# A change to a kernel

A Trainium2 kernel in raw Bass. Each change is traced through the code before it is run; then its result is given, and at the end why.

## The inputs

From the reference program:

~~~python
D_MODEL = 1024
BATCH = 1
SEQ = 256
DEPTH = 2
N_EVEN = (DEPTH + 1) // 2
N_ODD = DEPTH // 2
DN_ALPHA = (2.0 * DEPTH) ** 0.25
DN_BETA = (8.0 * DEPTH) ** -0.25
LN_EPS = 1e-5
NEG = -1e30
Q_BLOCK = 128
GM_WIDTH = D_MODEL // 2
GM_GROUPS = 4
GM_GROUP_DIM = GM_WIDTH // GM_GROUPS
GM_CHUNK = 128
MLA_HEADS = 8
MLA_NOPE = 64
MLA_ROPE = 32
MLA_V = 64
MLA_Q_RANK = D_MODEL // 4
MLA_KV_RANK = D_MODEL // 8
ROPE_BASE = 10000.0
AB_IN = 2 * GM_WIDTH + MLA_Q_RANK + MLA_KV_RANK + MLA_ROPE
AB_MIX = GM_WIDTH + MLA_HEADS * MLA_V
AB_SPLITS = (GM_WIDTH, 2 * GM_WIDTH, 2 * GM_WIDTH + MLA_Q_RANK,
             2 * GM_WIDTH + MLA_Q_RANK + MLA_KV_RANK)
NSA_HEADS = 16
NSA_GROUPS = 2
NSA_HPG = NSA_HEADS // NSA_GROUPS
NSA_DH = 64
NSA_CMP_LEN = 32
NSA_CMP_STRIDE = 16
NSA_CMP_HIDDEN = 256
NSA_SEL_LEN = 64
NSA_TOPK = 8
NSA_SEL_QBLOCK = 64
NSA_WINDOW = 512
NSA_BRANCHES = 3
NSA_KV = NSA_GROUPS * NSA_DH
C_MIX = NSA_HEADS * NSA_DH
NSA_FORCE = 1e4
MOE_GROUPS = 4
def setup_inputs(seed=0):
    out = dict(first_inputs(seed))
    for name, value in second_inputs(seed + 1).items():
        if name != "x":
            out[name + "_2"] = value
    return out
def setup_inputs(seed=0):
    import zlib
    import numpy as np
    out = dict(_drawn_inputs(seed))
    spreads = {}
    factors = {'ab_gm_ln_b': 7.038,
     'ab_mla_q_norm': 5.566,
     'ab_mla_kv_norm': 3.625,
     'c_cmp_pos': 3.972,
     'c_gate_b': 5.108,
     'moe_b_rg': 5.027,
     'moe_b_re': 5.488,
     'norm_mix_2': 7.652,
     'norm_ffn_2': 3.483,
     'attn_q_norm_2': 8.0,
     'attn_k_norm_2': 8.0,
     'moe_b_rg_2': 7.678,
     'moe_b_re_2': 6.547,
     'final_norm_2': 2.834}
    for name, (base, spread) in spreads.items():
        noise = np.random.default_rng([zlib.crc32(name.encode()), seed]).standard_normal(out[name].shape)
        drawn = base * np.exp(spread * noise) if base else spread * noise
        out[name] = __import__('jax').numpy.asarray(drawn.astype(out[name].dtype))
    for name, factor in factors.items():
        out[name] = (out[name] * factor).astype(out[name].dtype)
    return out
~~~

## The kernel

This version passes the check below. Parts that the changes do not touch are left out, as marked.

~~~python
from contextlib import ExitStack
import numpy as np
import concourse.bass as bass
from concourse import mybir
F32 = mybir.dt.float32
I32 = mybir.dt.int32
ALU = mybir.AluOpType
ACT = mybir.ActivationFunctionType
AX = mybir.AxisListType
P = 128
D = 1024
TOK = 256
TT = TOK // P
KC = D // P
NEG = -1e30
RING = 6
SLOT = 4096
FILL = 32
NG, EPG = 4, 8
NE = NG * EPG
CAP = 32
SIDE = P // CAP
ROUNDS = NE // SIDE
MAXPASS = TOK // CAP
# ... lines 25 to 27 left out
XSLOTS = 2
# ... lines 29 to 35 stand in the diff
        self.slot0 = 0
        self.moe = 0
        self.xt = 0
        self.h = 0
        self.ln = 0
# ... lines 41 to 47 left out
def build_model(nc, a, out, plan):
    with ExitStack() as ctx:
        def sb(name, shape, dt=F32):
            return ctx.enter_context(nc.sbuf_tensor(name, shape, dt))
        def sem(name):
            return ctx.enter_context(nc.semaphore(name))
        ring = sb("ring", [P, RING, SLOT])
        X = sb("X", [P, TT, D])
        XT = sb("XT", [P, KC, TOK])
        HM = sb("HM", [P, TT, D])
# ... lines 58 to 60 left out
        work = sb("work", [P, 11300])
        wr = sb("wr", [P, KC, 4 + NE])
        br = sb("br", [P, 4 + NE])
        ident = sb("ident", [P, P])
# ... lines 65 to 71 stand in the diff
        stat = sb("stat", [P, 64])
        half = sb("half", [P, 64])
        extra_f = sb("extra_f", [P, 4])
        extra_i = sb("extra_i", [1, 4, 2], I32)
        acc = ctx.enter_context(nc.psum_tensor("acc", [P, TT, D], F32))
        pa = ctx.enter_context(nc.psum_tensor("pa", [P, 2, 512], F32))
        pb = ctx.enter_context(nc.psum_tensor("pb", [P, 2, 512], F32))
        x_loaded = sem("x_loaded")
        consts = sem("consts")
        full = [sem(f"slot{i}_full") for i in range(RING)]
        freed = sem("slot_freed")
# ... lines 83 to 87 left out
        poo = sem("pool_step")
# ... lines 89 to 93 left out
        small = sem("small_loaded")
        out_done = sem("out_done")
        phase_done = sem("phase_done")
        S = {}
# ... lines 98 to 115 left out
        def bc(v, shape):
            return v.to_broadcast(shape)
        class Area:
            def __init__(self, t):
                self.t, self.at = t, 0
            def take(self, *shape, rows=P):
                n = 1
                for s in shape:
                    n *= s
                v = self.t[0:rows, self.at:self.at + n]
                self.at += n
                assert self.at <= self.t.shape[1], (self.at, self.t.shape)
                if len(shape) == 1:
                    return v
                names = " ".join(f"d{i}" for i in range(len(shape)))
                return v.rearrange(f"p ({names}) -> p {names}", **{f"d{i}": s for i, s in enumerate(shape) if i})
# ... lines 132 to 211 left out
        area = Area(work)
# ... lines 213 to 461 left out
        def moe_other(eng, ph, body, last=False):
# ... lines 463 to 472 left out
            base = eng.value_load(extra_i[0:1, ph.moe, 1:2], min_val=0, max_val=4 * (MAXPASS - 1))
# ... lines 474 to 485 left out
        def tables_pool(pool, link):
            g = nc.gpsimd
            g.memset(ones[:, :], 1.0).then_inc(consts, 1)
            g.memset(zeros[:, :], 0.0).then_inc(consts, 1)
            g.memset(half[:, :], -0.5).then_inc(consts, 1)
            link(g.memset(ident[:, :], 0.0))
            g.affine_select(out=ident[:, :], in_=ident[:, :], compare_op=ALU.not_equal, fill=1.0, base=0,
                            pattern=[[-1, P]], channel_multiplier=1).then_inc(consts, 1)
            link(g.memset(before[:, :], 1.0))
# ... lines 495 to 503 stand in the diff
            link(g.tensor_scalar(thresh[:, :], thresh[:, :], 1.0, float(CAP), ALU.add, ALU.mult))
            g.memset(extra_f[:, :], 0.0).then_inc(consts, 1)
        area = Area(work)
# ... lines 507 to 513 left out
        MODC = 6 * D // 512
# ... lines 515 to 518 left out
        def stream_sync(sp, w, q0, n, kk, width):
            for i in range(n):
                dst = ring[:, (q0 + i) % RING, 0:kk * width].rearrange("p (k c) -> p k c", k=kk)
                src = weights_of(w, slice(0, width), kk, i)
# ... lines 523 to 573 left out
        def mod_vector(dve, ph, link):
            n0 = MODC * ph.layer
# ... lines 576 to 584 left out
            dve.sem_inc(cond_ready, 1)
            for n in range(MODC):
                dve.wait_ge(row_ps, n0 + n + 1)
                last = v.tensor_copy(mod[:, n * 512:(n + 1) * 512], pb[:, n % 2, :])
                if ph.layer == 0 and n < 4:
                    last = v.tensor_copy(c_mod[:, n * 512:(n + 1) * 512], acc[:, n % 2, 0:512])
                last.then_inc(row_copied, 1)
# ... lines 592 to 691 stand in the diff
            last.then_inc(freed, 1)
        NH, HD, NKV = 16, 64, 4
        NKEY = 2 * TOK
        area = Area(work)
# ... lines 696 to 698 left out
        g_q = g_hct
        g_v = area.take(4, NKV * HD)
        g_tmp = area.take(D)
        area.at = 8800
# ... lines 703 to 724 stand in the diff
        def gqa_pool(pool, ph):
            pool.wait_ge(phase_done, ph.i)
            pool.dma_start(g_cx, a["ctx_2"][0].rearrange("(t p) d -> p t d", p=P)).then_inc(small, 16)
            pool.dma_start(g_rope_flat, a["rope_axes"].rearrange("(t p) e -> p t e", p=P)).then_inc(small, 16)
            pool.dma_start(g_gain[:, 0, :], a["attn_q_norm_2"][0].partition_broadcast(P)).then_inc(small, 16)
# ... lines 730 to 735 stand in the diff
            transpose_tensor(pe, HM)
            pe.wait_ge(cx_ready, 1)
            pe.wait_ge(xt_ready, 2 * (ph.xt + 1))
            transpose_tensor(pe, g_cx)
            pe.wait_ge(xt_ready, 2 * (ph.xt + 2))
# ... lines 741 to 759 left out
            for j in range(NKV):
                for t in range(4):
                    last = nc.tensor.transpose((pa, pb)[j // 2][:, j % 2, t * P:(t + 1) * P],
# ... lines 763 to 770 stand in the diff
            act.wait_ge(freed, ph.slot0 + 4)
            for t in range(TT):
# ... lines 773 to 782 stand in the diff
            squares(link, X, HM, 32, D)
# ... lines 784 to 787 left out
            dve.sem_inc(var_ready, 1)
            dve.wait_ge(ln_loaded, 32 * (ph.ln + 1))
# ... lines 790 to 828 left out
                    link(v.tensor_tensor(x2, x2, u1, ALU.add))
# ... lines 830 to 839 stand in the diff
        area = Area(work)
# ... lines 841 to 851 left out
        def fourier_tensor(pe, ph):
# ... lines 853 to 868 left out
            last.then_inc(f_done, 1)
# ... lines 870 to 876 stand in the diff
            for c in range(KC):
# ... lines 878 to 884 stand in the diff
        HQ = NOPE + ROPE
        GW = D // 2
        NGM = GW // P
# ... lines 888 to 890 left out
        wide = Area(mod)
# ... lines 892 to 896 left out
        area = Area(work)
        b_qt = area.take(NM, TOK)
        b_kt = area.take(NM, TOK)
        b_wuq = area.take(2, NM * HQ)
        b_bs = area.take(NGM, P)
        area.at = 8720
        b_wst = area.take(NGM, P)
        b_vals = area.take(TT, NM * MV)
# ... lines 905 to 913 left out
        hm = Area(HM[:, :, :].rearrange("p t d -> p (t d)"))
        b_lat = hm.take(TT, LAT)
# ... lines 916 to 924 stand in the diff
        lat_ready, latt_ps, latt_copied = sem("latents_ready"), sem("latents_t_ps"), sem("latents_t_copied")
        up_done, up_copied = sem("up_done"), sem("up_copied")
        b_qk, b_qkt, b_qktc = sem("mla_qk_ready"), sem("mla_qkt_ps"), sem("mla_qkt_copied")
# ... lines 928 to 952 stand in the diff
                    (b_bs, a["ab_gm_bs"][0].partition_broadcast(P))):
# ... lines 954 to 959 stand in the diff
        def ab_tensor(pe, ph):
# ... lines 961 to 969 stand in the diff
            for k in range(KC):
# ... lines 971 to 985 left out
            flat = pb[:, :, :].rearrange("p a c -> p (a c)")
# ... lines 987 to 1008 left out
            for h in range(NM):
                for t in range(TT):
                    at = (h % 4) * TOK + t * P
                    nc.tensor.transpose(acc[0:HQ, h // 4, at:at + P], b_q[:, t, h, :], ident[:, :])
                    at = (h % 2) * TOK + t * P
# ... lines 1014 to 1020 stand in the diff
# ... lines 1021 to 1023 left out
            act.wait_ge(freed, ph.slot0 + 4)
# ... lines 1025 to 1028 left out
            nc.scalar.copy(b_latt, pb[:, :, :].rearrange("p a (m c) -> p (a m) c", m=2)[:, 0:3, :]).then_inc(latt_copied, 1)
            act.wait_ge(up_done, 1)
            for t in range(TT):
                nc.scalar.copy(b_q[:, t, :, :].rearrange("p (a h) e -> p a (h e)", a=2),
                               acc[:, t, :].rearrange("p (a c) -> p a c", a=2)[:, :, 0:NM * HQ // 2])
# ... lines 1034 to 1043 stand in the diff
            dve.wait_ge(small, ph.small)
# ... lines 1045 to 1108 left out
            y = XT[:, 0:NGM, :]
            link(v.tensor_tensor(y.rearrange("p g (n t) -> p g n t", n=TT), pa[:, :, :].rearrange("p a (m n t) -> p (a m) n t", m=2, n=TT),
# ... lines 1111 to 1116 stand in the diff
            link(v.tensor_copy(b_k[:, :, :, NOPE:HQ], bc(b_kr.unsqueeze(2), [P, TT, NM, ROPE])))
# ... lines 1118 to 1122 left out
            dve.sem_inc(b_qk, 1)
            dve.wait_ge(b_qkt, 1)
# ... lines 1125 to 1132 stand in the diff
        CL, CS = 32, 16
        NB = TOK // CS - CL // CS + 1
        HID = 256
        SQ = SH * SD
        C_IN = SQ + 6 * SG * SD + 3 * SH
# ... lines 1138 to 1154 stand in the diff
        n_w2 = area.take(2, 2, SD)
        n_pos = area.take(2 * CC)
        n_gb = area.take(3 * SH)
# ... lines 1158 to 1192 stand in the diff
                stream_sync(sp, w, ph.slot0 + 4 + i, 1, CC, HID)
            stream_sync(sp, a["c_w_o"][0], ph.slot0 + 6, 2, 4, D)
        def nsa_pool(pool, ph):
            pool.wait_ge(phase_done, ph.i)
            for dst, src in ((n_w2[:, 0, :, :], a["c_w_ck2"][0].rearrange("(c p) n -> p c n", p=P)),
                             (n_w2[:, 1, :, :], a["c_w_cv2"][0].rearrange("(c p) n -> p c n", p=P)),
                             (n_pos, a["cmp_pos_cols"]), (n_gb, a["c_gate_b"][0].partition_broadcast(P))):
                pool.dma_start(dst, src).then_inc(small, 16)
            nc.gpsimd.memset(n_open, 1.0).then_inc(n_opened, 1)
            nc.gpsimd.memset(n_shut, 0.0).then_inc(n_opened, 1)
            pool.wait_ge(n_opened, 2)
# ... lines 1204 to 1209 stand in the diff
            input_wait(pe, ph)
            transpose_tensor(pe, X)
            pe.wait_ge(xt_ready, 2 * (ph.xt + 1))
            def w_of(k):
                return ring[:, (ph.slot0 + k // 2) % RING, 0:2 * C_IN].rearrange("p (k c) -> p k c", k=2)[:, k % 2, :]
            for k in range(KC):
# ... lines 1216 to 1218 left out
                end = dict(stop=(k == KC - 1), skip_group_check=True)
# ... lines 1220 to 1275 left out
            for t in range(TT):
                if t:
                    pe.wait_ge(n_tcp, 2)
                for h in range(SH):
# ... lines 1280 to 1292 stand in the diff
            act.wait_ge(freed, ph.slot0 + 6)
# ... lines 1294 to 1309 stand in the diff
                    seen = pb[:, i, g * TOK:(g + 1) * TOK]
                    src = bass.AP(seen.tensor, seen.offset, [list(seen.ap[0]), [2, CC], [CS, NB]])
                    last = v.tensor_tensor(n_ft[:, i, :, g * NB:(g + 1) * NB], src, bc(n_pos[:, i * CC:(i + 1) * CC].unsqueeze(2), [P, CC, NB]), ALU.add)
            last.then_inc(n_ftr, 1)
            dve.wait_ge(freed, ph.slot0 + 4)
# ... lines 1315 to 1318 left out
            v.tensor_tensor(n_gate, n_v[:, :, 3 * P:VW], bc(n_gb.unsqueeze(1), [P, TT, 3 * SH]), ALU.add).then_inc(n_gin, 1)
# ... lines 1320 to 1326 stand in the diff
            for t in range(TT):
# ... lines 1328 to 1334 stand in the diff
            dve.wait_ge(n_xout, 1)
            link(v.tensor_reduce(n_sum, n_e, AX.X, ALU.add))
# ... lines 1337 to 1339 left out
            link(v.tensor_tensor(n_e, n_e, bc(n_sum.unsqueeze(3), [P, TT, SH, NB]), ALU.mult))
            link(v.tensor_tensor(n_e, n_e, bc(n_open.unsqueeze(2), [P, TT, SH, NB]), ALU.mult))
# ... lines 1342 to 1350 stand in the diff
        last_ph = plan[-1]
# ... lines 1352 to 1404 left out
        def _(dve):
# ... lines 1406 to 1422 left out
            if final:
                squares(link, X, HM, 32, D)
                dve.sem_inc(var_ready, 1)
                dve.wait_ge(ln_loaded, 32 * (last_ph.ln + 2))
                dve.wait_ge(rstd_ready, last_ph.pow0 + last_ph.npow + 1)
                for t in range(TT):
                    link(nc.vector.scalar_tensor_tensor(X[:, t, :], X[:, t, :], stat[:, 32 + t:33 + t], gain[:, :], ALU.mult, ALU.mult))
                dve.sem_inc(phase_done, 1)
# ... lines 1431 to 1446 stand in the diff
        moe += kind == "moe"
# ... lines 1448 to 1454 stand in the diff
        plan.append(ph)
# ... lines 1456 to 1497 left out
~~~

## The check

Each version is built for the chip and then run in the instruction-level simulator with its race detector on. The run must end, and the outputs must be finite and agree with the reference within bounds. A version can fail by a data race, a semaphore race, a deadlock, NaN or inf, wrong values, a read of memory that it has not written, or a refusal by the build. The simulator fills memory that was never written with NaN and refuses most reads of bytes that still belong to an earlier tile.

## Change 1, to the kernel above

~~~diff
--- before.py
+++ after.py
@@ -29,7 +29,7 @@
 FN1, FN2 = D // 4, D // 2
 ALPHA = (2.0 * 2) ** 0.25
 LN_EPS, RMS_EPS = 1e-5, 1e-6
-CONSTS = 9
+CONSTS = 8
 class Phase:
     def __init__(self, kind, layer, fn=0):
         self.kind, self.layer, self.fn = kind, layer, fn
@@ -65,7 +65,7 @@
         ones = sb("ones", [P, P])
         zeros = sb("zeros", [P, P])
         before = sb("before", [P, P])
-        causal = sb("causal", [P, 3 * P])
+        causal = sb("causal", [P, P])
         iota = sb("iota", [P, CAP])
         iota_i = sb("iota_i", [P, CAP], I32)
         thresh = sb("thresh", [P, MAXPASS - 1])
@@ -495,9 +495,8 @@
             g.affine_select(out=before[:, :], in_=before[:, :], compare_op=ALU.is_gt, fill=0.0, base=0,
                             pattern=[[1, P]], channel_multiplier=-1).then_inc(consts, 1)
             link(g.memset(causal[:, :], 0.0))
-            for lo, wide, base in ((0, P, 0), (P, 2 * P, P)):
-                g.affine_select(out=causal[:, lo:lo + wide], in_=causal[:, lo:lo + wide], compare_op=ALU.is_ge, fill=NEG,
-                                base=base, pattern=[[-1, wide]], channel_multiplier=1).then_inc(consts, 1)
+            g.affine_select(out=causal[:, :], in_=causal[:, :], compare_op=ALU.is_ge, fill=NEG, base=0,
+                            pattern=[[-1, P]], channel_multiplier=1).then_inc(consts, 1)
             link(g.iota(iota_i[:, :], pattern=[[1, CAP]], base=0, channel_multiplier=0))
             g.tensor_copy(iota[:, :], iota_i[:, :]).then_inc(consts, 1)
             link(g.tensor_copy(thresh[:, :], iota_i[:, 0:MAXPASS - 1]))
@@ -592,100 +591,114 @@
             dve.wait_ge(row_copied, n0 + MODC)
         area = Area(work)
         area.at = 6144
-        t_e = area.take(2, 512)
-        t_d = area.take(2, 2, P)
-        t_pt = area.take(2, 512)
-        t_m = area.take(2, 2)
-        t_s = area.take(2, 2)
+        t_e = area.take(2, 2 * 512)
+        t_m = area.take(2, 4)
+        t_s = area.take(2, 4)
         s_done, s_masked, s_max, s_exp = sem("scores_done"), sem("scores_masked"), sem("scores_max"), sem("scores_exp")
-        s_sumr, s_diag, s_pt, s_ptc, s_pv = sem("sum_inverse"), sem("diag_ready"), sem("weights_ps"), sem("weights_copied"), sem("values_done")
-        heads_copied, mix_ready = sem("heads_copied"), sem("heads_ready")
-        def att_tensor(pe, n0, sp):
-            for i in range(sp["n"] + 2):
-                if i < sp["n"]:
+        s_sumr, s_norm, s_pt, s_ptc, s_pv = sem("sum_inverse"), sem("weights_ready"), sem("weights_ps"), sem("weights_copied"), sem("values_done")
+        s_gated, s_out = sem("gated_inverse"), sem("heads_copied")
+        def s_banks(i):
+            return (pa, pb)[i % 2]
+        CAUSAL = dict(rows=[(0, 0, P), (512, 2, TOK)], blocks=[(0, 0), (P, 512), (2 * P, P), (3 * P, 512 + TOK), (512, 512 + P), (512 + P, 512 + TOK + P)])
+        WHOLE = dict(rows=[(0, 0, 512)], blocks=[(b * P, b * P) for b in range(8)])
+        def pair_rows(v, lo, w):
+            return v[:, lo:lo + 2 * w].rearrange("p (u w) -> p u w", u=2)
+        def att_tensor(pe, ph, sp):
+            n0, n = ph.att0, ph.natt
+            for i in range(n + 3):
+                if i < n:
                     if i >= 2:
-                        pe.wait_ge(s_masked, n0 + i - 1)
-                    for cols, lhs, rhs in sp["scores"](i):
-                        last = nc.tensor.matmul(pa[:, i % 2, cols], lhs, rhs, start=True, stop=True)
+                        pe.wait_ge(s_exp, n0 + i - 1)
+                    for dst, lhs, rhs in sp["scores"](i, s_banks(i)):
+                        last = nc.tensor.matmul(dst, lhs, rhs, start=True, stop=True)
                     last.then_inc(s_done, 1)
-                j = i - 1
-                if 0 <= j < sp["n"]:
-                    pe.wait_ge(s_diag, n0 + j + 1)
-                    if j >= 2:
-                        pe.wait_ge(s_ptc, n0 + j - 1)
-                    for b, seg in enumerate(sp["blocks"]):
-                        last = nc.tensor.matmul(pb[:, j % 2, b * P:(b + 1) * P], t_e[:, j % 2, b * P:(b + 1) * P],
-                                                t_d[:, j % 2, seg, :], start=True, stop=True)
+                j = i - 2
+                if 0 <= j < n:
+                    pe.wait_ge(s_norm, n0 + j + 1)
+                    if j >= 1:
+                        pe.wait_ge(s_ptc, n0 + j)
+                    for dst, src in sp["blocks"]:
+                        last = nc.tensor.transpose(acc[:, 1, dst:dst + P], t_e[:, j % 2, src:src + P], ident[:, :])
                     last.then_inc(s_pt, 1)
-                j = i - 2
+                j = i - 3
                 if j >= 0:
                     pe.wait_ge(s_ptc, n0 + j + 1)
-                    for dst, lhs, rhs, first, end in sp["values"](j, t_pt[:, j % 2, :]):
+                    done = j // sp["per_pair"]
+                    if j % sp["per_pair"] == 0 and done:
+                        pe.wait_ge(s_out, ph.out0 + ph.nout - n // sp["per_pair"] + done)
+                    for dst, lhs, rhs, first, end in sp["values"](j, sp["pt"][:, j % 2, :]):
                         last = nc.tensor.matmul(dst, lhs, rhs, start=first, stop=end, skip_group_check=True)
                     last.then_inc(s_pv, 1)
-        def att_scalar(act, n0, sp):
+                if sp["extra"]:
+                    sp["extra"](pe, i)
+        def att_scalar(act, ph, sp):
+            n0, n = ph.att0, ph.natt
             w = len(sp["blocks"]) * P
-            for i in range(sp["n"] + 1):
-                if i < sp["n"]:
+            for i in range(n + 3):
+                if i < n:
                     act.wait_ge(s_max, n0 + i + 1)
-                    for k, (lo, hi) in enumerate(sp["segs"]):
-                        last = nc.scalar.activation(t_e[:, i % 2, lo:hi], t_e[:, i % 2, lo:hi], ACT.Exp, bias=t_m[:, i % 2, k:k + 1],
-                                                    accum_out=t_s[:, i % 2, k:k + 1])
+                    if i >= 2:
+                        act.wait_ge(s_pt, n0 + i - 1)
+                    flat = s_banks(i)[:, :, :].rearrange("p a c -> p (a c)")
+                    for lo, k, width in sp["rows"]:
+                        for u in range(2):
+                            c = slice(lo + u * width, lo + (u + 1) * width)
+                            last = nc.scalar.activation(t_e[:, i % 2, c], flat[:, c], ACT.Exp, bias=t_m[:, i % 2, k + u:k + u + 1],
+                                                        accum_out=t_s[:, i % 2, k + u:k + u + 1])
                     last.then_inc(s_exp, 1)
-                j = i - 1
-                if j >= 0:
+                j = i - 2
+                if 0 <= j < n:
                     act.wait_ge(s_pt, n0 + j + 1)
                     if j >= 2:
                         act.wait_ge(s_pv, n0 + j - 1)
-                    nc.scalar.copy(t_pt[:, j % 2, 0:w], pb[:, j % 2, 0:w]).then_inc(s_ptc, 1)
-        def att_vector(dve, n0, sp):
-            w = len(sp["blocks"]) * P
-            ns = len(sp["segs"])
+                    nc.scalar.copy(sp["pt"][:, j % 2, 0:w], acc[:, 1, 0:w]).then_inc(s_ptc, 1)
+                j = i - 3
+                if j >= 0 and j % sp["per_pair"] == sp["per_pair"] - 1:
+                    act.wait_ge(s_pv, n0 + j + 1)
+                    nc.scalar.copy(sp["out"][:, j // sp["per_pair"], :], acc[:, 0, 0:TOK]).then_inc(s_out, 1)
+                if sp["extra"]:
+                    sp["extra"](act, i)
+        def att_vector(dve, ph, sp):
+            n0, n = ph.att0, ph.natt
             v = nc.vector
-            for i in range(sp["n"] + 1):
-                if i < sp["n"]:
+            for i in range(n + 1):
+                if i < n:
                     dve.wait_ge(s_done, n0 + i + 1)
+                    flat = s_banks(i)[:, :, :].rearrange("p a c -> p (a c)")
+                    if sp["masked"]:
+                        for lo, k, width in sp["rows"]:
+                            x = pair_rows(flat, lo, width)[:, :, width - P:width]
+                            last = v.tensor_tensor(x, x, bc(causal[:, :].unsqueeze(1), [P, 2, P]), ALU.add)
+                        last.then_inc(s_masked, 1)
+                        dve.wait_ge(s_masked, ph.masked0 + i + 1)
                     if i >= 2:
-                        dve.wait_ge(s_pt, n0 + i - 1)
-                    if sp["mask"] is None:
-                        v.tensor_scalar(t_e[:, i % 2, 0:w], pa[:, i % 2, 0:w], sp["scale"], None, ALU.mult).then_inc(s_masked, 1)
-                    else:
-                        v.scalar_tensor_tensor(t_e[:, i % 2, 0:w], pa[:, i % 2, 0:w], sp["scale"], sp["mask"], ALU.mult, ALU.add).then_inc(s_masked, 1)
-                    dve.wait_ge(s_masked, n0 + i + 1)
-                    for k, (lo, hi) in enumerate(sp["segs"]):
-                        last = v.tensor_reduce(t_m[:, i % 2, k:k + 1], t_e[:, i % 2, lo:hi], AX.X, ALU.max, negate=True)
+                        dve.wait_ge(s_exp, n0 + i - 1)
+                    for lo, k, width in sp["rows"]:
+                        last = v.tensor_reduce(t_m[:, i % 2, k:k + 2], pair_rows(flat, lo, width), AX.X, ALU.max, negate=True)
                     last.then_inc(s_max, 1)
                 j = i - 1
                 if j >= 0:
                     dve.wait_ge(s_exp, n0 + j + 1)
-                    v.reciprocal(t_s[:, j % 2, 0:ns], t_s[:, j % 2, 0:ns]).then_inc(s_sumr, 1)
+                    sums = t_s[:, j % 2, 0:2 * len(sp["rows"])]
+                    v.reciprocal(sums, sums).then_inc(s_sumr, 1)
                     dve.wait_ge(s_sumr, n0 + j + 1)
-                    for k in range(ns):
-                        if sp["gate"]:
-                            last = v.tensor_scalar(t_d[:, j % 2, k, :], ident[:, :], t_s[:, j % 2, k:k + 1], sp["gate"](j)[:, k:k + 1],
-                                                   ALU.mult, ALU.mult)
-                        else:
-                            last = v.tensor_scalar(t_d[:, j % 2, k, :], ident[:, :], t_s[:, j % 2, k:k + 1], None, ALU.mult)
-                    last.then_inc(s_diag, 1)
-        def heads_scalar(act, ph):
-            act.wait_ge(s_pv, ph.att0 + ph.natt)
-            nc.scalar.copy(XT[:, KC - 4:KC - 2, :] if ph.kind == "ab" else XT[:, 0:4, :],
-                           acc[:, 0, 0:512].rearrange("p (k c) -> p k c", c=TOK) if ph.kind == "ab"
-                           else acc[:, 0, :].rearrange("p (k c) -> p k c", c=TOK)).then_inc(heads_copied, 1)
-        def heads_vector(dve, ph):
-            dve.wait_ge(s_pv, ph.att0 + ph.natt)
-            nc.vector.tensor_copy(XT[:, KC - 2:KC, :] if ph.kind == "ab" else XT[:, 4:8, :],
-                                  acc[:, 0, 512:D].rearrange("p (k c) -> p k c", c=TOK) if ph.kind == "ab"
-                                  else acc[:, 1, :].rearrange("p (k c) -> p k c", c=TOK)).then_inc(heads_copied, 1)
-        def out_tensor(pe, ph, q0):
-            pe.wait_ge(heads_copied, 2 * (ph.mix + 1))
+                    if sp["gate"]:
+                        sums = sums.rearrange("p (t u) -> p t u", u=2)
+                        v.tensor_tensor(sums, sums, sp["gate"](j), ALU.mult).then_inc(s_gated, 1)
+                        dve.wait_ge(s_gated, j + 1)
+                    for lo, k, width in sp["rows"]:
+                        x = pair_rows(t_e[:, j % 2, :], lo, width)
+                        last = v.tensor_tensor(x, x, bc(t_s[:, j % 2, k:k + 2].unsqueeze(2), [P, 2, width]), ALU.mult)
+                    last.then_inc(s_norm, 1)
+        def out_tensor(pe, ph, q0, src=XT):
+            pe.wait_ge(s_out, ph.out0 + ph.nout)
             for c in range(KC):
                 if c % 4 == 0:
                     slot_wait(pe, q0 + c // 4)
                 w = ring[:, (q0 + c // 4) % RING, :].rearrange("p (k c) -> p k c", k=4)[:, c % 4, :]
                 for t in range(TT):
                     for h in range(2):
-                        last = nc.tensor.matmul(acc[:, t, h * 512:(h + 1) * 512], XT[:, c, t * P:(t + 1) * P], w[:, h * 512:(h + 1) * 512],
+                        last = nc.tensor.matmul(acc[:, t, h * 512:(h + 1) * 512], src[:, c, t * P:(t + 1) * P], w[:, h * 512:(h + 1) * 512],
                                                 start=(c == 0), stop=(c == KC - 1))
                 if c == 3:
                     last.then_inc(freed, 1)
@@ -703,22 +716,25 @@
         g_rope_flat = area.take(TT, 64)
         g_rope = g_rope_flat.rearrange("p t (s a e) -> p t s a e", s=2, a=2)
         g_gain = area.take(2, HD)
-        g_kt = work[:, 9200:11248].rearrange("p (j t) -> p j t", j=NKV)
-        cx_ready, kv_copied, q_copied = sem("context_ready"), sem("kv_copied"), sem("q_copied")
+        g_kte = work[:, 9200:11248].rearrange("p (j t) -> p j t", j=NKV)
+        g_kto = XT[:, :, :].rearrange("p (j a) t -> p j (a t)", j=NKV)
+        g_out = HM[:, :, :].rearrange("p t (k c) -> p (t k) c", c=TOK)
+        cx_ready, kt_cleared, q_copied = sem("context_ready"), sem("keys_cleared"), sem("q_copied")
         qk_ready, qkt_ps, qkt_copied = sem("qk_ready"), sem("qkt_ps"), sem("qkt_copied")
         def gqa_spec():
-            def scores(i):
-                h, t = i // TT, i % TT
-                r = slice(64 * (h % 2), 64 * (h % 2) + 64)
-                yield slice(0, NKEY), g_q[r, h // 2, t * P:(t + 1) * P], g_kt[r, h // (NH // NKV), :]
+            def scores(i, banks):
+                pair, t = i // TT, i % TT
+                for u, keys in enumerate((g_kte, g_kto)):
+                    yield banks[:, u, :], g_q[:, pair, t * P:(t + 1) * P], keys[:, 2 * pair // (NH // NKV), :]
             def values(i, weights):
-                h, t = i // TT, i % TT
-                dst = acc[64 * (h % 2):64 * (h % 2) + 64, h // 8, (h // 2 % 4) * TOK + t * P:(h // 2 % 4) * TOK + (t + 1) * P]
-                j = h // (NH // NKV)
+                pair, t = i // TT, i % TT
+                j = 2 * pair // (NH // NKV)
                 for b in range(4):
-                    yield dst, g_v[:, b, j * HD:(j + 1) * HD], weights[:, b * P:(b + 1) * P], b == 0, b == 3
-            return dict(n=NH * TT, scores=scores, values=values, blocks=[0, 0, 0, 0], segs=[(0, NKEY)], mask=None,
-                        scale=HD ** -0.5, gate=None)
+                    for u in range(2):
+                        yield (acc[u * HD:(u + 1) * HD, 0, t * P:(t + 1) * P], g_v[:, b, j * HD:(j + 1) * HD],
+                               weights[:, (4 * u + b) * P:(4 * u + b + 1) * P], b == 0, b == 3)
+            return dict(WHOLE, scores=scores, values=values, masked=False, gate=None, per_pair=TT, extra=None, out=g_out,
+                        pt=work[:, 0:2048].rearrange("p (a c) -> p a c", a=2))
         def gqa_sync(sp, ph):
             stream_sync(sp, a["attn_w_qkv_2"][0], ph.slot0, 4, 2, D + 2 * NKV * HD)
             stream_sync(sp, a["attn_w_o_2"][0], ph.slot0 + 4, 2, 4, D)
@@ -730,6 +746,9 @@
             pool.dma_start(g_gain[:, 1, :], a["attn_k_norm_2"][0].partition_broadcast(P)).then_inc(small, 16)
             gain_pool(pool, ph.ln, a["norm_mix_2"][ph.layer])
             pow_pool(pool, ph.pow0, slice(32, 36))
+            pool.wait_ge(freed, ph.slot0 + 4)
+            nc.gpsimd.memset(g_kte[HD:P, :, :], 0.0).then_inc(kt_cleared, 1)
+            nc.gpsimd.memset(g_kto[0:HD, :, :], 0.0).then_inc(kt_cleared, 1)
             pow_pool(pool, ph.pow0 + 1, slice(0, 48))
         def gqa_tensor(pe, ph):
             input_wait(pe, ph)
@@ -763,8 +782,9 @@
                                                work[:, (t * NKV + j) * P:(t * NKV + j + 1) * P], ident[:, :])
             last.then_inc(qkt_ps, 1)
             pe.wait_ge(qkt_copied, 2)
-            att_tensor(pe, ph.att0, gqa_spec())
-            out_tensor(pe, ph, ph.slot0 + 4)
+            pe.wait_ge(kt_cleared, 2)
+            att_tensor(pe, ph, gqa_spec())
+            out_tensor(pe, ph, ph.slot0 + 4, g_out)
         def gqa_scalar(act, ph):
             transpose_scalar(act, ph.xt, XT)
             transpose_scalar(act, ph.xt + 1, g_hct)
@@ -773,10 +793,10 @@
                 last = nc.scalar.copy(HM[:, t, :], acc[:, t, :])
             last.then_inc(q_copied, 1)
             act.wait_ge(qkt_ps, 1)
-            nc.scalar.copy(g_q[:, 0:4, :], acc[:, 0, :].rearrange("p (k c) -> p k c", c=TOK))
-            nc.scalar.copy(g_kt[:, 0:2, :], pa[:, :, :]).then_inc(qkt_copied, 1)
-            att_scalar(act, ph.att0, gqa_spec())
-            heads_scalar(act, ph)
+            nc.scalar.mul(g_q[:, 0:4, :], acc[:, 0, :].rearrange("p (k c) -> p k c", c=TOK), HD ** -0.5)
+            nc.scalar.copy(g_kte[0:HD, 0:2, :], pa[0:HD, :, :])
+            nc.scalar.copy(g_kto[HD:P, 0:2, :], pa[HD:P, :, :]).then_inc(qkt_copied, 1)
+            att_scalar(act, ph, gqa_spec())
         def gqa_vector(dve, ph, link):
             v = nc.vector
             dve.wait_ge(small, ph.small)
@@ -830,10 +850,10 @@
             link(v.tensor_copy(work[:, 0:2048].rearrange("p (n u e) -> p n u e", u=2, e=HD)[:, :, 1, :], keys))
             dve.sem_inc(qk_ready, 1)
             dve.wait_ge(qkt_ps, 1)
-            v.tensor_copy(g_q[:, 4:8, :], acc[:, 1, :].rearrange("p (k c) -> p k c", c=TOK))
-            v.tensor_copy(g_kt[:, 2:4, :], pb[:, :, :]).then_inc(qkt_copied, 1)
-            att_vector(dve, ph.att0, gqa_spec())
-            heads_vector(dve, ph)
+            v.tensor_scalar(g_q[:, 4:8, :], acc[:, 1, :].rearrange("p (k c) -> p k c", c=TOK), HD ** -0.5, None, ALU.mult)
+            v.tensor_copy(g_kte[0:HD, 2:4, :], pb[0:HD, :, :])
+            v.tensor_copy(g_kto[HD:P, 2:4, :], pb[HD:P, :, :]).then_inc(qkt_copied, 1)
+            att_vector(dve, ph, gqa_spec())
             dve.wait_ge(freed, ph.slot0 + 6)
             gated_vector(dve, link, 2)
         GD = D // 4
@@ -870,7 +890,7 @@
             out_tensor(pe, ph, ph.slot0)
         def fourier_scalar(act, ph):
             act.wait_ge(f_done, 1)
-            nc.scalar.copy(XT[:, 0:4, :], acc[:, 0, :].rearrange("p (k c) -> p k c", c=TOK)).then_inc(heads_copied, 1)
+            nc.scalar.copy(XT[:, 0:4, :], acc[:, 0, :].rearrange("p (k c) -> p k c", c=TOK)).then_inc(s_out, 1)
         def fourier_vector(dve, ph, link):
             v = nc.vector
             norm_vector(dve, ph, link, 0)
@@ -878,7 +898,7 @@
                 dve.wait_ge(f_ps, c + 1)
                 v.tensor_copy(f_a[:, c, :], (pa, pb)[c // 2 % 2][:, c % 2, :]).then_inc(f_copied, 1)
             dve.wait_ge(f_done, 1)
-            v.tensor_copy(XT[:, 4:8, :], acc[:, 1, :].rearrange("p (k c) -> p k c", c=TOK)).then_inc(heads_copied, 1)
+            v.tensor_copy(XT[:, 4:8, :], acc[:, 1, :].rearrange("p (k c) -> p k c", c=TOK)).then_inc(s_out, 1)
             dve.wait_ge(freed, ph.slot0 + 2)
             gated_vector(dve, link, 2)
         NM, NOPE, ROPE, MV = 8, 64, 32, 64
@@ -916,9 +936,12 @@
         b_wuk = hm.take(NM * NOPE)
         b_wuv = hm.take(NM * MV)
         b_posi = hm.take(TT).bitcast(I32)
-        b_ws = t_pt
-        b_mask = t_d[:, 0, 0, :]
-        b_rot = t_e
+        area = Area(work)
+        area.at = 6144
+        b_rot = area.take(2, 512)
+        b_ws = area.take(NGM, P)
+        b_mask = area.take(P)
+        pad_cleared = sem("padding_cleared")
         ws_ps, ws_ready = sem("mixing_t_ps"), sem("mixing_ready")
         ang_ready, trig_ready, gelu_ready = sem("angles_ready"), sem("trig_ready"), sem("gelu_ready")
         vn_ready, gm_ps, gm_read = sem("gmlp_normed"), sem("gmlp_ps"), sem("gmlp_read")
@@ -928,25 +951,26 @@
         TWO_PI = (6.28125, 1.93500518798828125e-3, 3.0198368e-7)
         MAGIC = 1.5 * 2.0 ** 23
         def ab_spec():
-            def scores(i):
-                yield slice(0, P), b_qt[0:HQ, i, 0:P], b_kt[0:HQ, i, 0:P]
-                yield slice(P, 3 * P), b_qt[0:HQ, i, P:TOK], b_kt[0:HQ, i, :]
+            def scores(i, banks):
+                for t in range(TT):
+                    for u in range(2):
+                        w = (t + 1) * P
+                        yield banks[:, t, u * w:(u + 1) * w], b_qt[:, 2 * i + u, t * P:(t + 1) * P], b_kt[:, 2 * i + u, 0:w]
             def values(i, weights):
-                r = slice(64 * (i % 2), 64 * (i % 2) + 64)
-                at = (i // 2) * TOK
-                v = b_vals[:, :, i * MV:(i + 1) * MV]
-                yield acc[r, 0, at:at + P], v[:, 0, :], weights[:, 0:P], True, True
-                yield acc[r, 0, at + P:at + TOK], v[:, 0, :], weights[:, P:2 * P], True, False
-                yield acc[r, 0, at + P:at + TOK], v[:, 1, :], weights[:, 2 * P:3 * P], False, True
-            return dict(n=NM, scores=scores, values=values, blocks=[0, 1, 1], segs=[(0, P), (P, 3 * P)],
-                        mask=causal[:, :], scale=HQ ** -0.5, gate=None)
+                for t in range(TT):
+                    for u in range(2):
+                        w = TOK - t * P
+                        yield (acc[u * MV:(u + 1) * MV, 0, t * P:TOK], b_vals[:, t, (2 * i + u) * MV:(2 * i + u + 1) * MV],
+                               weights[:, t * 512 + u * w:t * 512 + (u + 1) * w], t == 0, t == 1)
+            return dict(CAUSAL, scores=scores, values=values, masked=True, gate=None, per_pair=1, extra=None, out=XT[:, NGM:KC, :],
+                        pt=work[:, 4096:6144].rearrange("p (a c) -> p a c", a=2))
         def ab_sync(sp, ph):
             stream_sync(sp, a["ab_w_in"][0], ph.slot0, 4, 2, AB_IN)
             stream_sync(sp, a["ab_w_o"][0], ph.slot0 + 4, 2, 4, D)
         def ab_pool(pool, ph):
             for dst, src in (
                     (b_posi, a["pos_cols"]), (b_freq, a["freqs"][0].partition_broadcast(P)),
-                    (b_ws.rearrange("p a (g s) -> p (a g) s", g=4)[:, 0:NGM, :], a["ab_gm_ws"][0].rearrange("g t s -> t g s")),
+                    (b_ws, a["ab_gm_ws"][0].rearrange("g t s -> t g s")),
                     (b_wuq, a["ab_mla_w_uq"][0].rearrange("(c p) n -> p c n", p=P)),
                     (b_wuk, a["ab_mla_w_uk"][0]), (b_wuv, a["ab_mla_w_uv"][0]),
                     (b_qg, a["ab_mla_q_norm"][0].partition_broadcast(P)), (b_kvg, a["ab_mla_kv_norm"][0].partition_broadcast(P)),
@@ -954,6 +978,8 @@
                 pool.dma_start(dst, src).then_inc(small, 16)
             pool.dma_start(gain[:, 0:GW], a["ab_gm_ln_g"][0].partition_broadcast(P)).then_inc(ln_loaded, 16)
             pool.dma_start(gain[:, GW:D], a["ab_gm_ln_b"][0].partition_broadcast(P)).then_inc(ln_loaded, 16)
+            nc.gpsimd.memset(b_qt[HQ:P, :, :], 0.0).then_inc(pad_cleared, 1)
+            nc.gpsimd.memset(b_kt[HQ:P, :, :], 0.0).then_inc(pad_cleared, 1)
             pow_pool(pool, ph.pow0, slice(0, 6))
             gain_pool(pool, ph.res, a["ln1_g"][0], a["ln1_b"][0])
             pow_pool(pool, ph.pow0 + 1, slice(32, 34))
@@ -961,9 +987,8 @@
             input_wait(pe, ph)
             transpose_tensor(pe, X)
             pe.wait_ge(small, ph.small)
-            ws = b_ws.rearrange("p a (g s) -> p (a g) s", g=4)
             for g in range(NGM):
-                last = nc.tensor.transpose(acc[:, 0, g * P:(g + 1) * P], ws[:, g, :], ident[:, :])
+                last = nc.tensor.transpose(acc[:, 0, g * P:(g + 1) * P], b_ws[:, g, :], ident[:, :])
             last.then_inc(ws_ps, 1)
             pe.wait_ge(xt_ready, 2 * (ph.xt + 1))
             pe.wait_ge(ws_ready, 1)
@@ -1014,7 +1039,8 @@
                     last = nc.tensor.transpose((pa, pb)[h // 4][0:HQ, h // 2 % 2, at:at + P], b_k[:, t, h, :], ident[:, :])
             last.then_inc(b_qkt, 1)
             pe.wait_ge(b_qktc, 2)
-            att_tensor(pe, ph.att0, ab_spec())
+            pe.wait_ge(pad_cleared, 2)
+            att_tensor(pe, ph, ab_spec())
             out_tensor(pe, ph, ph.slot0 + 4)
         def ab_scalar(act, ph):
             transpose_scalar(act, ph.xt, XT)
@@ -1034,10 +1060,9 @@
             nc.scalar.copy(b_vals, pa[:, :, :]).then_inc(up_copied, 1)
             act.wait_ge(b_qkt, 1)
             for i in range(2):
-                last = nc.scalar.copy(b_qt[0:HQ, 4 * i:4 * i + 4, :], acc[0:HQ, i, :].rearrange("p (h c) -> p h c", c=TOK))
+                last = nc.scalar.mul(b_qt[0:HQ, 4 * i:4 * i + 4, :], acc[0:HQ, i, :].rearrange("p (h c) -> p h c", c=TOK), HQ ** -0.5)
             last.then_inc(b_qktc, 1)
-            att_scalar(act, ph.att0, ab_spec())
-            heads_scalar(act, ph)
+            att_scalar(act, ph, ab_spec())
         def ab_vector(dve, ph, link):
             v = nc.vector
             transpose_vector(dve, ph.xt, XT)
@@ -1111,6 +1136,7 @@
                                  bc(b_bs.unsqueeze(2), [P, NGM, TT, P]), ALU.add))
             dve.sem_inc(gm_read, 1)
             link(v.tensor_tensor(y, y, b_u, ALU.mult))
+            dve.sem_inc(s_out, 1)
             dve.wait_ge(up_done, 1)
             for t in range(TT):
                 link(v.tensor_copy(b_k[:, t, :, 0:NOPE], pb[:, t, :].rearrange("p (h e) -> p h e", e=NOPE)))
@@ -1125,8 +1151,7 @@
             for i, bank in enumerate((pa, pb)):
                 last = v.tensor_copy(b_kt[0:HQ, 4 * i:4 * i + 4, :], bank[0:HQ, :, :].rearrange("p a (h c) -> p (a h) c", h=2))
             last.then_inc(b_qktc, 1)
-            att_vector(dve, ph.att0, ab_spec())
-            heads_vector(dve, ph)
+            att_vector(dve, ph, ab_spec())
             dve.wait_ge(freed, ph.slot0 + 6)
             ln_vector(dve, ph, link)
         SH, SG, SD = 16, 2, 64
@@ -1138,17 +1163,17 @@
         CC = CL * SD // P
         VW = 3 * P + 3 * SH
         wide = Area(mod)
-        n_pct = wide.take(TT * SH, P, rows=NB)
+        n_pct = wide.take(SH, TOK)
         n_qt = wide.take(KC, TOK)
         hm = Area(HM[:, :, :].rearrange("p t d -> p (t d)"))
-        n_kt = hm.take(2, SG, TOK)
-        n_v = hm.take(TT, VW)
+        n_kt = hm.take(2, 2, SG, TOK)
         area = Area(work)
+        n_v = area.take(TT, VW)
         n_ft = area.take(2, CC, SG * NB)
         n_hid = area.take(2, HID)
         n_hidt = area.take(2, 2, SG * NB)
         n_kc = area.take(SG * NB)
-        n_vc = area.take(SG, SD, rows=NB)
+        n_vc = area.take(SG, SD)
         n_e = area.take(TT, SH, NB)
         n_open = area.take(TT, NB)
         n_shut = area.take(TT, NB)
@@ -1158,35 +1183,34 @@
         n_gate = area.take(TT, 3 * SH)
         n_max = area.take(TT, SH)
         n_sum = area.take(TT, SH)
-        assert area.at <= 6144
+        assert area.at <= 5120
+        n_cleared = sem("nsa_cleared")
         n_first, n_second, n_ftr, n_hps, n_hcp, n_htps, n_htcp = (sem(n) for n in (
             "nsa_projected", "nsa_copied", "blocks_ready", "hidden_ps", "hidden_copied", "hidden_t_ps", "hidden_t_copied"))
         n_cps, n_ccp, n_sps, n_xin, n_xout, n_pr, n_tps, n_tcp, n_opened, n_gin, n_gout, n_vr = (sem(n) for n in (
             "compressed_ps", "compressed_copied", "block_scores_ps", "block_exp_in", "block_exp_out", "block_weights_ready",
             "block_weights_ps", "block_weights_copied", "masks_ready", "gates_in", "gates_out", "token_values_ready"))
         def nsa_spec():
-            def scores(i):
-                h, br = i // 2, i % 2
-                r = slice(64 * (h % 2), 64 * (h % 2) + 64)
-                key = n_kt[r, br, h // (SH // SG), :]
-                yield slice(0, P), n_qt[r, h // 2, 0:P], key[:, 0:P]
-                yield slice(P, 3 * P), n_qt[r, h // 2, P:TOK], key
+            def scores(i, banks):
+                pair, br = i // 2, i % 2
+                for t in range(TT):
+                    w = (t + 1) * P
+                    yield banks[:, t, 0:2 * w], n_qt[:, pair, t * P:(t + 1) * P], n_kt[:, :, br, 2 * pair // (SH // SG), 0:w]
             def values(i, weights):
-                h, br = i // 2, i % 2
-                g = h // (SH // SG)
-                r = slice(64 * (h % 2), 64 * (h % 2) + 64)
-                at = (h // 2 % 4) * TOK
-                d0, d1 = acc[r, h // 8, at:at + P], acc[r, h // 8, at + P:at + TOK]
-                v = n_v[:, :, br * 2 * P + g * SD:br * 2 * P + (g + 1) * SD]
+                pair, br = i // 2, i % 2
+                g = 2 * pair // (SH // SG)
+                dst = [acc[u * SD:(u + 1) * SD, 0, 0:TOK] for u in range(2)]
                 if br == 0:
-                    yield d0, n_vc[:, g, :], n_pct[:, h, :], True, False
-                    yield d1, n_vc[:, g, :], n_pct[:, SH + h, :], False, False
-                yield d0, v[:, 0, :], weights[:, 0:P], False, br == 1
-                yield d1, v[:, 0, :], weights[:, P:2 * P], False, False
-                yield d1, v[:, 1, :], weights[:, 2 * P:3 * P], False, br == 1
-            return dict(n=2 * SH, scores=scores, values=values, blocks=[0, 1, 1], segs=[(0, P), (P, 3 * P)],
-                        mask=causal[:, :], scale=SD ** -0.5,
-                        gate=lambda i: n_gate[:, :, (i % 2 + 1) * SH + i // 2])
+                    for u in range(2):
+                        yield dst[u], n_vc[:, g, :], n_pct[:, 2 * pair + u, :], True, False
+                for t in range(TT):
+                    for u in range(2):
+                        w = TOK - t * P
+                        yield (dst[u][:, t * P:TOK], n_v[:, t, br * 2 * P + g * SD:br * 2 * P + (g + 1) * SD],
+                               weights[:, t * 512 + u * w:t * 512 + (u + 1) * w], False, br == 1 and t == 1)
+            return dict(CAUSAL, scores=scores, values=values, masked=True, per_pair=2, extra=None, out=XT,
+                        pt=work[:, 9200:11248].rearrange("p (a c) -> p a c", a=2),
+                        gate=lambda i: n_gate[:, :, (i % 2 + 1) * SH + i // 2 * 2:(i % 2 + 1) * SH + i // 2 * 2 + 2])
         def nsa_sync(sp, ph):
             stream_sync(sp, a["c_w_in"][0], ph.slot0, 4, 2, C_IN)
             for i, w in enumerate((a["c_w_ck1"][0], a["c_w_cv1"][0])):
@@ -1204,6 +1228,8 @@
             for m, fill in ((n_open, 0.0), (n_shut, NEG)):
                 nc.gpsimd.affine_select(out=m, in_=m, compare_op=ALU.is_ge, fill=fill, base=-(CL - 1),
                                         pattern=[[P, TT], [-CS, NB]], channel_multiplier=1).then_inc(n_opened, 1)
+            for z in (n_vc, n_kt[SD:P, 0, :, :, :], n_kt[0:SD, 1, :, :, :], n_pct):
+                nc.gpsimd.memset(z, 0.0).then_inc(n_cleared, 1)
             gain_pool(pool, ph.ln, a["ln1_g"][ph.layer], a["ln1_b"][ph.layer])
             pow_pool(pool, ph.pow0, slice(32, 34))
         def nsa_tensor(pe, ph):
@@ -1280,13 +1306,14 @@
                     last = nc.tensor.transpose(acc[0:NB, h // 8, (h % 8) * P:(h % 8 + 1) * P], n_e[:, t, h, :], ident[:, :])
                 last.then_inc(n_tps, 1)
             pe.wait_ge(n_tcp, 4)
-            att_tensor(pe, ph.att0, nsa_spec())
+            pe.wait_ge(n_cleared, 4)
+            att_tensor(pe, ph, nsa_spec())
             out_tensor(pe, ph, ph.slot0 + 6)
         def nsa_scalar(act, ph):
             transpose_scalar(act, ph.xt, XT)
             act.wait_ge(n_first, 1)
             for i in range(TT):
-                last = nc.scalar.copy(n_qt[:, 4 * i:4 * i + 4, :], acc[:, i, :].rearrange("p (k c) -> p k c", c=TOK))
+                last = nc.scalar.mul(n_qt[:, 4 * i:4 * i + 4, :], acc[:, i, :].rearrange("p (k c) -> p k c", c=TOK), SD ** -0.5)
             last.then_inc(n_ccp, 1)
             act.wait_ge(n_gin, 1)
             nc.scalar.activation(n_gate, n_gate, ACT.Sigmoid).then_inc(n_gout, 1)
@@ -1294,16 +1321,19 @@
             nc.scalar.activation(n_hid[0:SG * NB, :, :], pb[0:SG * NB, :, 0:HID], ACT.Gelu_apprx_tanh).then_inc(n_hcp, 1)
             act.wait_ge(n_xin, 1)
             nc.scalar.activation(n_e, n_e, ACT.Exp).then_inc(n_xout, 1)
+            act.wait_ge(n_cleared, 4)
             for t in range(TT):
                 act.wait_ge(n_tps, t + 1)
-                nc.scalar.copy(n_pct[:, t * SH:t * SH + 8, :], acc[0:NB, 0, :].rearrange("p (h c) -> p h c", c=P)).then_inc(n_tcp, 1)
-            att_scalar(act, ph.att0, nsa_spec())
-            heads_scalar(act, ph)
+                nc.scalar.copy(n_pct[0:NB, 0:8, t * P:(t + 1) * P], acc[0:NB, 0, :].rearrange("p (h c) -> p h c", c=P)).then_inc(n_tcp, 1)
+            att_scalar(act, ph, nsa_spec())
         def nsa_vector(dve, ph, link):
             v = nc.vector
             transpose_vector(dve, ph.xt, XT)
             dve.wait_ge(n_first, 1)
-            v.tensor_copy(n_kt, pa[:, :, :].rearrange("p i (g c) -> p i g c", g=SG)).then_inc(n_second, 1)
+            for u in range(2):
+                r = slice(u * SD, (u + 1) * SD)
+                last = v.tensor_copy(n_kt[r, u, :, :, :], pa[r, :, :].rearrange("p i (g c) -> p i g c", g=SG))
+            last.then_inc(n_second, 1)
             dve.wait_ge(small, ph.small)
             for i in range(2):
                 for g in range(SG):
@@ -1320,7 +1350,8 @@
             dve.wait_ge(n_htps, 1)
             v.tensor_copy(n_hidt, pb[:, 0, 0:128].rearrange("p (i c n) -> p i c n", i=2, c=2)[:, :, :, 0:SG * NB]).then_inc(n_htcp, 1)
             dve.wait_ge(n_cps, 1)
-            v.tensor_copy(n_vc, pb[0:NB, 1, SD:3 * SD].rearrange("p (g e) -> p g e", g=SG))
+            dve.wait_ge(n_cleared, 4)
+            v.tensor_copy(n_vc[0:NB, :, :], pb[0:NB, 1, SD:3 * SD].rearrange("p (g e) -> p g e", g=SG))
             v.tensor_copy(n_kc, pb[:, 1, 0:SG * NB]).then_inc(n_ccp, 1)
             dve.wait_ge(n_sps, 1)
             dve.wait_ge(n_opened, 4)
@@ -1328,7 +1359,7 @@
                 for u in range(2):
                     half_n = SH // 2 * NB
                     last = v.scalar_tensor_tensor(n_e[:, t, u::2, :], pa[:, u, t * half_n:(t + 1) * half_n].rearrange("p (h n) -> p h n", n=NB),
-                                                  SD ** -0.5, bc(n_shut[:, t, :].unsqueeze(1), [P, SH // 2, NB]), ALU.mult, ALU.add)
+                                                  1.0, bc(n_shut[:, t, :].unsqueeze(1), [P, SH // 2, NB]), ALU.mult, ALU.add)
             link(last)
             link(v.tensor_reduce(n_max, n_e, AX.X, ALU.max))
             v.tensor_tensor(n_e, n_e, bc(n_max.unsqueeze(3), [P, TT, SH, NB]), ALU.subtract).then_inc(n_xin, 1)
@@ -1342,9 +1373,8 @@
             dve.sem_inc(n_pr, 1)
             for t in range(TT):
                 dve.wait_ge(n_tps, t + 1)
-                v.tensor_copy(n_pct[:, t * SH + 8:(t + 1) * SH, :], acc[0:NB, 1, :].rearrange("p (h c) -> p h c", c=P)).then_inc(n_tcp, 1)
-            att_vector(dve, ph.att0, nsa_spec())
-            heads_vector(dve, ph)
+                v.tensor_copy(n_pct[0:NB, 8:SH, t * P:(t + 1) * P], acc[0:NB, 1, :].rearrange("p (h c) -> p h c", c=P)).then_inc(n_tcp, 1)
+            att_vector(dve, ph, nsa_spec())
             dve.wait_ge(freed, ph.slot0 + 8)
             ln_vector(dve, ph, link)
         block = ctx.enter_context(nc.Block())
@@ -1431,16 +1461,17 @@
 def make_plan(kinds):
     plan = []
     slot = RING if kinds[0][0] == "moe" else 0
-    moe = xt = h = ln = pow_ = small = att = mix = 0
+    moe = xt = h = ln = pow_ = small = att = out_ = masked = 0
     for i, (kind, layer, fn) in enumerate(kinds):
         ph = Phase(kind, layer, fn)
         ph.i = i
         block1 = kind in ("ab", "nsa") or fn == FN1
         if not block1 and kind != "mod":
             h += 1
-        ph.slot0, ph.moe, ph.xt, ph.h, ph.ln, ph.pow0, ph.att0, ph.mix = slot, moe, xt, h, ln, pow_, att, mix
+        ph.slot0, ph.moe, ph.xt, ph.h, ph.ln, ph.pow0, ph.att0, ph.out0, ph.masked0 = slot, moe, xt, h, ln, pow_, att, out_, masked
         ph.npow = {"ab": 2, "nsa": 1, "moe": 1, "gqa": 2, "fourier": 1, "mod": 0}[kind]
-        ph.natt = {"ab": 8, "nsa": 32, "gqa": 32}.get(kind, 0)
+        ph.natt = {"ab": 4, "nsa": 16, "gqa": 16}.get(kind, 0)
+        ph.nout = {"ab": 5, "nsa": 8, "gqa": 8, "fourier": 2}.get(kind, 0)
         small += 16 * {"ab": 9, "nsa": 4, "moe": 0, "gqa": 4, "fourier": 1, "mod": 2}[kind]
         ph.small = small
         slot += ph.slots()
@@ -1448,7 +1479,8 @@
         xt += {"mod": 0, "fourier": 0, "gqa": 2}.get(kind, 1)
         pow_ += ph.npow
         att += ph.natt
-        mix += kind in ("ab", "nsa", "gqa", "fourier")
+        out_ += ph.nout
+        masked += ph.natt if kind in ("ab", "nsa") else 0
         ph.res = ln + (kind == "ab")
         ln += {"mod": 0, "ab": 2}.get(kind, 1)
         h += block1
~~~

### Trace

1. Hunks in order.
- `CONSTS` 9→8; `causal` shrinks to [P,P], one `affine_select` fewer.
- Shared attention rewritten: scores into `pa`/`pb` by `i % 2`, transposes into `acc[:,1]`, values into `acc[:,0,0:TOK]`; `t_e` 2×1024 at 6144; new `s_norm`, `s_gated`, `s_out`; `out_tensor` takes `src`.
- gqa: `g_kte` in `work`, `g_kto` in `XT`, `g_out` in `HM`, Pool memsets, `kt_cleared`.
- fourier: `heads_copied`→`s_out`.
- ab: `b_rot`, `b_ws`, `b_mask` re-placed; `pad_cleared` memsets; extra `s_out` increment.
- nsa: `n_pct`, `n_kt`, `n_v`, `n_vc` reshaped or moved; four memsets, `n_cleared`.
- Plan: `natt`, `nout`, `out0`, `masked0`.

2. `consts`. One increment is removed and the constant drops by one. Printed increments: ones, zeros, half, ident, before, causal, iota, extra_f = 8. Matches.

3. Score banks. PE at step i waits `s_exp >= n0+i-1`, so exp of i-2 has left the same bank. DVE masks after `s_done`, reduces after `s_masked`; ACT reads after `s_max`. DVE does not touch that bank again until `s_done` of i+2. `t_m[i%2]` is rewritten after `s_exp >= n0+i-1`. Closed by those waits.

4. `t_e`, `t_s`. Exp i waits `s_pt >= n0+i-1`; transposes of i-2 waited `s_norm`, so the DVE reads of `t_s` and `t_e` are finished. Deadlock question: PE step i issues scores i, then transposes i-2. ACT step i needs `s_max` i+1 and `s_pt` i-1, both from PE step i, which needs `s_exp` of i-2, `s_norm` of i-2 and `s_ptc` of i-3 (ACT step i-1, needing `s_pt` of PE step i-1 and `s_pv` of j-2). All earlier. No cycle.

5. `acc[:,1]` is banks 2-3, `acc[:,0,0:TOK]` bank 0. Transposes j wait `s_ptc >= n0+j`. CAUSAL blocks write columns 0..767 and the copy reads w=768. Sources: t=0 exp fills 0:256, t=1 fills 512:1024; sources 0, 512, 128, 768, 640, 896 all lie in there. Values for t=0 read `u*256:(u+1)*256`: u=0 holds (0),(512), u=1 holds (128),(768). For t=1, 512+u·128 holds 640 and 896. The layout is right.

6. `s_out` arithmetic. ab: nout 5, n/per_pair 4, wait is out0+1+done. The DVE `sem_inc(s_out,1)` precedes `b_qk`, hence the whole attention, so out0+1+done means `done` ACT copies. nsa and gqa: 8−8+done. The ACT copy of pair done-1 sits in ACT step j+2, needing `s_pv` of j-1, from PE step j+2; PE waits in step j+3. No cycle. `out_tensor` waits out0+nout, all copies. `s_gated` waits j+1 without offset; only nsa gates, and `n_cleared`-style constants show one nsa phase.

7. Accumulation flags in bank 0. u=0 writes partitions 0-63, u=1 64-127, different quadrants. ab: `start` at t=0 covers columns 0:256, t=1 adds on 128:256. nsa: `start` on the `n_vc` matmul, the rest add. gqa: trip t=1 starts at 128:256 after t=0 is complete; the Trainium skill (PSUM — Partial Sum Buffer) states that the first-matmul flag clears bits, not data, so 0:128 survives to the copy. nsa scores use a moving operand [128,2,w], N ≤ 512, one bank.

8. gqa memsets. `g_kto[0:HD]` lies in `XT`; Pool waits `freed >= slot0+4`, the end of the projections that read `XT`. `g_kte` 9200:11248 against the area from 8800: rope 128 + gain 128 ends at 9056, clear. Copies write the other partition halves. `pt` = `work[0:2048]` held the duplicated keys, read by transposes before `qkt_ps`. `g_out` in `HM` is written after attention starts; `q` in `HM` was transposed before `qkt_ps`. The location of `g_cx` is left out. Space before `t_e`: `g_tmp` placement unchanged.

9. ab memsets. HQ = 96, so `b_qt[96:128]` = `work[96:128, 0:2048]`, `b_kt` 2048:4096, start partition 96. `ab_pool` as printed begins directly with its DMA loop, with no `phase_done` wait, unlike `gqa_pool` and `nsa_pool`; that fits ab being first in the plan, where no earlier user of `work` exists. The plan list is left out. Do other ab buffers alias `work[0:4096]`? `b_u`, `b_q`, `b_k` come from `wide` or from after `b_vals` (8720+512+1024 = 10256); lines 892-896 and 905-913 are left out. `b_rot` 6144:7168, `b_ws` 7168:7680, `b_mask` 7680:7808, below 8720; all used before attention. `pt` 4096:6144 covers `b_wuq` (4096:5632) and `b_bs` (5632:6144): the up-projection ends before `up_done`, the `b_bs` read before `gm_read`; both precede the first `pt` copy through `b_qk`.

10. nsa space. `n_v` 2×432 = 864, `n_ft` 2·16·30 = 960, `n_hid` 512, `n_hidt` 120, `n_kc` 30, `n_vc` 128, `n_e` 480, masks 60, `n_w2` 256, `n_pos` 32, `n_gb` 48, `n_gate` 96, max/sum 64: 3650 ≤ 5120. `n_pct` 4096 + `n_qt` 2048 = 6144, as before. `n_kt` 2048 fills `HM` exactly. The `n_hidt` view and the rest are unchanged.

11. nsa memsets. Pool waits `phase_done` first. `n_vc` and `n_pct` are cleared whole, so their partial writers must follow the clears, which `n_cleared >= 4` covers. ACT waits before its `n_pct` copy; DVE waits before `n_vc[0:NB]`, which also precedes its `n_pct[0:NB, 8:SH]` copy in program order. The `n_kt` memsets hit `[64:128, 0]` and `[0:64, 1]`; DVE writes `[0:64,0]` and `[64:128,1]`, disjoint. PE waits `n_cleared` before attention. After `phase_done`, Pool can reach the memsets without depending on DVE, so no cycle.

12. nsa values. `n_qt` now carries SD^-0.5, and the block-score factor becomes 1.0, consistent if block scores read `n_qt` (lines left out; the old copy was the only q source printed). Transposed `n_e[:,t,h]` lands in `n_pct[0:NB,h,tP:(t+1)P]`. Gate slice [P,TT,2] matches `sums` as (t,u), k = 0 and 2. `out=XT` overwrites chunk `pair` after all `XT` readers finished.

13. Phase entry of attention. First transposes into `acc[:,1]` and scores into `pa`/`pb` follow `qkt_copied`, `b_qktc`, `n_tcp` ≥ 4. For gqa, `qkt_copied` rides on the last ACT and DVE copy; the first scores overwrite `pa` after it. The earlier ACT `mul` into `g_q` is covered because, per the Trainium skill (PSUM — Partial Sum Buffer), these queues are strict FIFO. In nsa, `pa` and `pb` reads by DVE end before `n_pr`.

14. Same-engine pairs. The masking adds touch disjoint columns; the reduce waits `s_masked`, with `masked0` counting ab and nsa only. Normalising multiplies wait `s_sumr` or `s_gated`. `tensor_tensor(x, x, causal)` has one PSUM input. The ACT out copy of the next pair writes a different chunk. The `pt[j%2]` rewrite waits `s_pv >= n0+j-1`. In gqa, values trip t=1 of a pair write bank 0 with no reader active, since the copy follows `s_pv` of t=1.

15. Weighing. No step reached a failure in printed lines. The riskiest new accesses are the DVE writes into the fully cleared `n_vc` and `n_pct`, closed by `dve.wait_ge(n_cleared, 4)`, and the reuse of bank 0, closed by the `s_out` wait in `att_tensor`. The residual risk is a race of the ab or gqa memsets with an unprinted alias. The forecast is a pass.

Verdict before the run: it passes the check (chance of passing: 62 in 100).

### Result

The version failed with a data race.

~~~text
RaceCondition: Serialization hazard (Pool instruction with Q7 core 6 writing SBUF partitions 96-111 then Pool instruction with Q7 core 0 writing SBUF partitions 96-111): the earlier instruction is Pool instruction #19 and engine Pool is only synchronized with Pool instructions through #18 when the current instruction issues; two Q7 cores both reading, or both writing, the same 16 SBUF partitions at the same time can corrupt data and hang the Pool engine (seen on trn2 hardware). Make the Pool engine wait for the earlier instruction's completion before it issues the current one.
Earlier instruction:
I-1125 :  PL Memset wait:S[pool_step]>=6 out=[dt.float32@extra_f_set:[[4, 128], [1, 4]]] mode=Const constant=0  update:S[consts]++1
Current instruction:
I-1137 :  PL Memset out=[dt.float32@work_set+1084800:[[11300, 32], [1, 2048]]] mode=Const constant=0  update:S[padding_cleared]++1
~~~

## Trying a fix

The message orders two Pool memsets. Instruction #19 clears all 128 partitions of `extra_f`, so core 6 writes 96-111. The next compute instruction, after eleven DMA issues, clears `b_qt[HQ:P]`; its cores count from partition 96, so core 0 writes 96-111. Pool knows completion only through #18. The added `b_qt` memset line set this off. A repair needs Pool to wait for completion whenever the start partition changes: `consts` before the pads, `pad_cleared` after them, before the `pow_pool` call, which likely spans all partitions. The same slip stands in `nsa_pool`, where `n_kt[SD:P]` follows full memsets and `n_pct` follows it, and in `gqa_pool` before its second `pow_pool`. Its first memset likely gets order through `freed`.

~~~diff
--- before.py
+++ after.py
@@ -750,4 +750,5 @@
             nc.gpsimd.memset(g_kte[HD:P, :, :], 0.0).then_inc(kt_cleared, 1)
             nc.gpsimd.memset(g_kto[0:HD, :, :], 0.0).then_inc(kt_cleared, 1)
+            pool.wait_ge(kt_cleared, 2)
             pow_pool(pool, ph.pow0 + 1, slice(0, 48))
         def gqa_tensor(pe, ph):
@@ -979,6 +980,8 @@
             pool.dma_start(gain[:, 0:GW], a["ab_gm_ln_g"][0].partition_broadcast(P)).then_inc(ln_loaded, 16)
             pool.dma_start(gain[:, GW:D], a["ab_gm_ln_b"][0].partition_broadcast(P)).then_inc(ln_loaded, 16)
+            pool.wait_ge(consts, CONSTS)
             nc.gpsimd.memset(b_qt[HQ:P, :, :], 0.0).then_inc(pad_cleared, 1)
             nc.gpsimd.memset(b_kt[HQ:P, :, :], 0.0).then_inc(pad_cleared, 1)
+            pool.wait_ge(pad_cleared, 2)
             pow_pool(pool, ph.pow0, slice(0, 6))
             gain_pool(pool, ph.res, a["ln1_g"][0], a["ln1_b"][0])
@@ -1229,6 +1232,8 @@
                 nc.gpsimd.affine_select(out=m, in_=m, compare_op=ALU.is_ge, fill=fill, base=-(CL - 1),
                                         pattern=[[P, TT], [-CS, NB]], channel_multiplier=1).then_inc(n_opened, 1)
-            for z in (n_vc, n_kt[SD:P, 0, :, :, :], n_kt[0:SD, 1, :, :, :], n_pct):
+            pool.wait_ge(n_opened, 4)
+            for i, z in enumerate((n_vc, n_kt[SD:P, 0, :, :, :], n_kt[0:SD, 1, :, :, :], n_pct)):
                 nc.gpsimd.memset(z, 0.0).then_inc(n_cleared, 1)
+                pool.wait_ge(n_cleared, i + 1)
             gain_pool(pool, ph.ln, a["ln1_g"][ph.layer], a["ln1_b"][ph.layer])
             pow_pool(pool, ph.pow0, slice(32, 34))
~~~

Each change of start partition now has a completion wait in front of it. The waits count increments that Pool itself issued earlier: 8 of `consts`, 2 of `pad_cleared`, 2 of `kt_cleared`, 4 of `n_opened` and up to 4 of `n_cleared`, so none can block on a later event. No space is added. The run stopped early, so an alias in left-out lines or a later attention race may still be hidden; that is the main risk. Chance of passing: 70 in 100.

The patched version passed the check.

The pass confirms that these waits order the named pair, a cure; the patched version was not run on a chip, and no hunk ran alone. "Each change of start partition now has a completion wait" is false: none stands between `g_kte[HD:P]` and `g_kto[0:HD]`, which share no partitions. For the same reason a repair does not need a wait "whenever the start partition changes", but only where the two instructions share partitions. The `n_opened` wait and the one between the `n_kt` halves add order beyond need. `pow_pool` and the order through `freed` rest on left-out lines.

## Why change 1 failed

The rule comes from the message: two Q7 cores must not both write, or both read, the same 16 partitions at once, even in different tensors. Before the change the printed Pool compute operands all start at partition 0, so one core serves a given group of 16 in each. The hazard is real on trn2; the Trainium skill (GPSIMD Engine Reference) agrees that consecutive Pool instructions are no barrier between cores.

The trace in hindsight. Step 9 stood at the spot. It noted "start partition 96" and that `ab_pool` has "no `phase_done` wait", then asked only whether other buffers alias `work[0:4096]`. Steps 8 and 11 also judged their memsets by bytes and by the other engines, and step 14, "Same-engine pairs", left out Pool. With `ab` first in the plan, as step 9 inferred, the printed end of `tables_pool` shows the neighbour; the plan list itself is left out. Step 15 feared "an unprinted alias", but the pair shares no bytes.

Step 13 covers the ACT `mul` into `g_q` by queue order and the `qkt_copied` increment on the later ACT copy. The patched version keeps those lines, and its pass settles nothing about the chip there. The counts in steps 2, 5, 8, 9 and 10 hold.

To carry over. When a change adds or moves a GpSimd compute instruction, or changes the start partition of its operand, list the Pool compute instructions before and after it that write partitions it also writes, or read partitions it also reads, in any tensor. Where the start partitions differ, check that a wait on a completion semaphore, direct or through another engine, or an explicit drain stands between the two.
